# A change to a kernel

A Trainium2 kernel in raw Bass. Each change is traced through the code before it is run; then its result is given, and at the end why.

## The inputs

From the reference program:

~~~python
D_MODEL = 2048
BATCH = 1
SEQ = 256
DEPTH = 1
PLE_DIM = 256
GDN_HEADS = 8
GDN_DK = 128
GDN_DV = 128
GDN_CONV = 4
GDN_CHUNK = 64
MOBA_HEADS = 8
MOBA_DH = 128
MOBA_BLOCK = 256
MOBA_TOPK = 3
MOBA_Q_BLOCK = 64
D_FF = -(-8 * D_MODEL // (3 * 256)) * 256
RMS_EPS = 1e-6
GDN_QK_W = GDN_HEADS * GDN_DK
GDN_V_W = GDN_HEADS * GDN_DV
MOBA_W = MOBA_HEADS * MOBA_DH
MIX_W = GDN_V_W + MOBA_W
IN_SPLITS = (GDN_QK_W, GDN_QK_W, GDN_V_W, GDN_V_W, GDN_HEADS, GDN_HEADS, MOBA_W, MOBA_W, MOBA_W)
IN_W = sum(IN_SPLITS)
CONV_W = 2 * GDN_QK_W + GDN_V_W
kernel_name = "hybrid_gdn_moba_parallel_heads"
_drawn_inputs = setup_inputs
def setup_inputs(seed: int = 0) -> dict:
    key = jax.random.key(seed)
    ks = jax.random.split(key, 20)
    f32 = jnp.float32
    nrm = lambda k, shape, s: jax.random.normal(k, shape, f32) * s
    gain = lambda k, shape: 1.0 + 0.02 * jax.random.normal(k, shape, f32)
    dt = jnp.exp(jax.random.uniform(ks[6], (DEPTH, GDN_HEADS), f32, np.log(1e-3), np.log(1e-1)))
    return {
        "x": jax.random.normal(ks[0], (BATCH, SEQ, D_MODEL), f32),
        "p": jax.random.normal(ks[1], (DEPTH, BATCH, SEQ, PLE_DIM), f32),
        "attn_norm": gain(ks[2], (DEPTH, D_MODEL)),
        "w_in": nrm(ks[3], (DEPTH, D_MODEL, IN_W), D_MODEL ** -0.5),
        "conv_w": nrm(ks[4], (DEPTH, CONV_W, GDN_CONV), GDN_CONV ** -0.5),
        "A_log": jnp.log(jax.random.uniform(ks[5], (DEPTH, GDN_HEADS), f32, 1.0, 16.0)),
        "dt_bias": dt + jnp.log(-jnp.expm1(-dt)),
        "gdn_norm": gain(ks[7], (DEPTH, GDN_DV)),
        "q_norm": gain(ks[8], (DEPTH, MOBA_DH)),
        "k_norm": gain(ks[9], (DEPTH, MOBA_DH)),
        "w_o": nrm(ks[10], (DEPTH, MIX_W, D_MODEL), MIX_W ** -0.5),
        "ffn_norm": gain(ks[11], (DEPTH, D_MODEL)),
        "w_gate": nrm(ks[12], (DEPTH, D_MODEL, D_FF), D_MODEL ** -0.5),
        "w_up": nrm(ks[13], (DEPTH, D_MODEL, D_FF), D_MODEL ** -0.5),
        "w_down": nrm(ks[14], (DEPTH, D_FF, D_MODEL), D_FF ** -0.5),
        "ple_norm": gain(ks[15], (DEPTH, D_MODEL)),
        "w_ple_gate": nrm(ks[16], (DEPTH, D_MODEL, D_MODEL), D_MODEL ** -0.5),
        "w_ple_proj": nrm(ks[17], (DEPTH, PLE_DIM, D_MODEL), PLE_DIM ** -0.5),
    }
def setup_inputs(seed=0):
    import zlib
    import numpy as np
    out = dict(_drawn_inputs(seed))
    spreads = {}
    factors = {'attn_norm': 4.014,
     'gdn_norm': 7.059,
     'q_norm': 8.0,
     'k_norm': 8.0,
     'ffn_norm': 12.793,
     'ple_norm': 200.0,
     'p': 8.0,
     'w_ple_gate': 8.0,
     'w_ple_proj': 8.0}
    for name, (base, spread) in spreads.items():
        noise = np.random.default_rng([zlib.crc32(name.encode()), seed]).standard_normal(out[name].shape)
        drawn = base * np.exp(spread * noise) if base else spread * noise
        out[name] = __import__('jax').numpy.asarray(drawn.astype(out[name].dtype))
    for name, factor in factors.items():
        out[name] = (out[name] * factor).astype(out[name].dtype)
    return out
~~~

## The kernel

This version passes the check below. Parts that the changes do not touch are left out, as marked.

~~~python
from contextlib import ExitStack
import concourse.bass as bass
from concourse import mybir
ALU = mybir.AluOpType
ACT = mybir.ActivationFunctionType
AX_X = mybir.AxisListType.X
F32 = mybir.dt.float32
F32R = mybir.dt.float32r
P = 128
TOK = 256
NT = TOK // P
D = 2048
KT = D // P
CB = 512
FF = 5632
HEADS = 8
HG = 4
PLE = 256
CONV = 4
EPS = 1e-6
BANKS = 4
RING = 4
KU = 2
LEAD = 3
CHAN = 3 * HEADS
C_Z, C_BA, C_MOBA = 3 * HEADS * P, 4 * HEADS * P, 4 * HEADS * P + 2 * HEADS
LEVELS = 7
NEG = -1e30
UPB = KT // KU
U_QKV, B_QKV = 0, 0
U_Z, B_Z = U_QKV + 6 * UPB, 6
U_MIX, B_MIX = U_Z + 2 * UPB, 8
U_WO, B_WO = U_MIX + 6 * UPB, 14
FF_A, FF_B = 6, 5
U_GUA, B_GUA = U_WO + 4 * UPB, 18
U_DA, B_DA = U_GUA + FF_A * 2 * UPB, B_GUA + 2 * FF_A
U_GUB, B_GUB = U_DA + 4 * (FF_A * 4 // KU), B_DA + 4
U_DB, B_DB = U_GUB + FF_B * 2 * UPB, B_GUB + 2 * FF_B
U_PP, B_PP = U_DB + 4 * (FF_B * 4 // KU), B_DB + 4
U_PG, B_PG = U_PP + 4, B_PP + 4
UNITS = U_PG + 4 * UPB
assert not any(u % RING for u in (U_QKV, U_Z, U_MIX, U_WO, U_GUA, U_DA, U_GUB, U_DB, U_PP, U_PG))
QKV_BLOCKS = [(kind, half) for half in range(2) for kind in range(3)]
H2 = P // 2
SPLIT_STEPS = {f"{n}{l}" for n in "YZ" for l in range(1, LEVELS - 1)}
TWO_BANKS = SPLIT_STEPS | {"ct"}
LATER = {"c1": "ct", "c0": "ct", "cs": "ct", "cm": "ct", "o_s": "o", "o_n": "o", "m_sq": "mT", "m_n": "mT", "sx": "sc", "sn": "sc"}
def chunk_steps(b):
    steps = ["q_tok", "k_tok", "gcrow", "v_tok", "rest", "gramQ", "gramA", "rest"]
    for l in range(1, LEVELS - 1):
        steps += [f"Y{l}", f"Z{l}"]
    steps += [f"TT{LEVELS - 2}", f"Y{LEVELS - 1}", "ZT"]
    if b % 2:
        steps += ["ks", "u", "qs", "o", "rest", "o_s", "rest", "o_n", "rest", "ogT"]
    else:
        steps += ["u", "S", "o", "rest", "o_s", "rest", "rest", "o_n", "rest", "ogT"]
    return [(s, b) for s in steps]
def plan():
    first = [("gains", 0), ("x", 0), ("x", 1)]
    gates = {U_QKV + UPB: ("baT", 0), U_QKV + 2 * UPB + 1: ("ba", 0), U_QKV + 2 * UPB + 5: ("gc", 0)}
    at = {u: [[], []] for u in range(UNITS)}
    for g in range(2, KT // 2):
        at[U_QKV + g - 2][1].append(("x", g))
    at[U_QKV + 6][1].append(("taps", 0))
    at[U_QKV + 7][1].append(("gains", 1))
    for n in range(6):
        u = U_QKV + (n + 1) * UPB
        at[u][1].append(("ct", n))
        at[u + 1][1].append(("c1", n))
        at[u + 2][1].append(("c0", n))
        at[u + 3][0].append(("cs", n))
        at[u + 3][1].append(("cm", n))
    at[U_WO + 20][1].append(("p", 0))
    chains = [chunk_steps(0) + chunk_steps(2), chunk_steps(1) + chunk_steps(3)]
    done = [0, 0]
    lag = 2
    m_units = [U_MIX + (1 + j) * UPB + 2 + t for j in range(4) for t in range(NT)]
    conv_units = [U_QKV + n * UPB + j for n in range(4, 7) for j in range(4)]
    for u in range(U_QKV + 3 * UPB + 4, U_WO - 1):
        steps = []
        for c in (1, 0):
            ready = done[c] < len(chains[c]) and (c == 0 or done[0] == len(chains[0]) or done[1] + lag <= done[0])
            if ready and chains[c][done[c]][0] == "rest":
                done[c] += 1
            elif ready and u not in m_units + conv_units:
                steps.insert(0 if steps and steps[0][0] == "gramA" else len(steps), chains[c][done[c]])
                done[c] += 1
        at[u][1] += steps
    assert done == [len(c) for c in chains]
    for j in range(4):
        for t in range(NT):
            u = U_MIX + (1 + j) * UPB + 2 + t
            at[u][1].append(("m_sq", 2 * j + t))
            at[u + 3][1].append(("m_n", 2 * j + t))
            at[u + 6][0].append(("mT", 2 * j + t))
    for i, u in enumerate((U_WO - 11, U_WO - 8, U_WO - 5, U_WO - 2)):
        for k in range(2):
            at[u][k].append(("sc", 2 * i + k))
            at[u + 1][k].append(("sx", 2 * i + k))
            at[u + 2][k].append(("sn", 2 * i + k))
            at[u + 4][k].append(("pT", 2 * i + k))
            at[u + 6][k].append(("pv", 2 * i + k))
    for n in range(4):
        for g in range(2):
            late = (U_PP + 1 + g, U_PP + 3)[n - 2] if n > 1 else 0
            at[U_WO + ((16, 18, 26)[n] if n < 3 else 33 + 2 * g)][g].append(("hA", 2 * n + g))
            at[late or U_DB + FF_B * 8 // KU + 3 + 2 * n][g if n != 2 else 0].append(("hB", 2 * n + g))
    order = first[:]
    for u in range(UNITS):
        order += ([gates[u]] if u in gates else []) + at[u][0] + at[u][1]
    position = {s: n for n, s in enumerate(order)}
    last_read, uses, banks = [-1] * BANKS, [0] * BANKS, {}
    for n, (s, b) in enumerate(order):
        if s not in LATER:
            for key in [(s, b)] + ([(s + "+", b)] if s in TWO_BANKS else []):
                i = BANKS - 1 if (s, b) == ("hA", UPB - 1) else last_read.index(min(last_read))
                banks[key] = i, uses[i]
                uses[i] += 1
                last_read[i] = position[{"ct": ("cs", b), "baT": ("ct", 1)}.get(s, (s, b))]
    banks.update({(s, b): banks[LATER[s], b] for s, b in order if s in LATER})
    return first, at, banks
X_PIECES = ((0, CB // 2), (CB // 2, CB), (CB, 2 * CB), (2 * CB, 3 * CB), (3 * CB, D))
X_PIECE_OF = (0, 1, 2, 2, 3, 3, 4, 4)
LAST_PIECES = ((0, 0, CB), (1, 0, CB // 2), (1, CB // 2, CB))
MIXED = (4, 5, 7)
PLAIN = [g for g in range(UPB) if g not in MIXED]
SEQ = ([("gate", g) for g in PLAIN[:4]] + [("gate", MIXED[0]), ("up", MIXED[0])] + [("gate", g) for g in PLAIN[4:]]
       + [("gate", MIXED[1]), ("up", MIXED[1])] + [("up", PLAIN[0])]
       + [("gate", MIXED[2]), ("up", MIXED[2])] + [("up", g) for g in PLAIN[1:]])
assert len(SEQ) == 2 * UPB
FIRST_SEQ = [("gate", g) for g in PLAIN]
for n, m in enumerate(MIXED):
    FIRST_SEQ += [("gate", m), ("up", m)] + [("up", g) for g in (PLAIN[n:n + 1] if n < len(MIXED) - 1 else PLAIN[n:])]
assert len(FIRST_SEQ) == 2 * UPB
def down_order(n):
    groups = n * 4 // KU
    mixed, plain = (groups - 2, groups - 1), range(groups - 2)
    seq = [(0, g) for g in plain]
    for q, g in enumerate(mixed):
        seq += [(0, g), (1, g)] + [(1, p) for p in (plain[2:] if q else plain[:2])]
    assert len(seq) == 2 * groups
    return seq, mixed, seq.index((1, mixed[-1]))
WO_MIXED = (2, 3)
WO_SEQS = [[(0, 0), (0, 1), (0, 4), (0, 5), (0, 6), (1, 0), (0, 7), (0, 2), (1, 2), (1, 1), (1, 4), (0, 3), (1, 3),
            (1, 5), (1, 6), (1, 7)]]
assert all(sorted(seq) == [(side, g) for side in range(2) for g in range(UPB)] for seq in WO_SEQS)
WO_SEQ = [(m, side, g) for m, seq in enumerate(WO_SEQS) for side, g in seq]
WO_END = [seq.index((1, WO_MIXED[-1])) for seq in WO_SEQS]
FORMS_AT = {U_WO + 2: 0, U_WO + 5: 1}
MIX_WO, MIX_GUA = 0, len(WO_MIXED) * len(WO_SEQS)
MIX_DA = MIX_GUA + FF_A * len(MIXED)
MIX_GUB, MIX_DB = MIX_DA + 4, MIX_DA + 4 + FF_B * len(MIXED)
MIX_PG = MIX_DB + 4
SUMS = 8
PG_MIXED = (4, 5)
PG_PLAIN = [g for g in range(UPB) if g not in PG_MIXED]
PG_SEQ = [(0, g) for g in PG_PLAIN]
for n, m in enumerate(PG_MIXED):
    PG_SEQ += [(0, m), (1, m)] + [(1, g) for g in PG_PLAIN[3 * n:3 * n + 3]]
PG_END = PG_SEQ.index((1, PG_MIXED[-1]))
assert len(PG_SEQ) == 2 * UPB
def build(nc, A):
    FIRST, AT, BANK_OF = plan()
    with ExitStack() as ctx:
        place = [16512]
        def sb(name, shape, dtype=F32, at=None):
            size = 4
            for n in shape[1:]:
                size *= n
            where = place[0] if at is None else at
            if at is None:
                place[0] += (size + 31) // 32 * 32
            return nc.alloc_sbuf_tensor_at(name, shape, dtype, offset=where)
        def sem(name):
            return ctx.enter_context(nc.semaphore(name))
        def bank(name):
            return ctx.enter_context(nc.psum_tensor(name, [P, CB], F32))
        xT_hi = sb("xT_hi", [P, KT, TOK], F32R)
        xT_lo = sb("xT_lo", [P, KT, TOK], F32R)
        raw = [sb(f"raw{i}", [P, KU, CB]) for i in range(RING)]
        w_hi = [sb(f"w_hi{i}", [P, KU, CB], F32R) for i in range(RING)]
        w_lo = [sb(f"w_lo{i}", [P, KU, CB], F32R) for i in range(RING)]
        mix = place[0]
        KIB = 1024
        place[0] += 64 * KIB
        ch = sb("ch", [P, CHAN, TOK], at=mix)
        og_hi = sb("og_hi", [P, HEADS, TOK], F32R, at=mix)
# ... lines 188 to 191 left out
        G = [{n: sb(f"{n}{c}", [P, HG, P], at=mix + (40 + 12 * c + 2 * i) * KIB) for i, n in enumerate(names)}
# ... lines 193 to 257 left out
        NROW = 3 * KT + 3
# ... lines 259 to 267 left out
        G_ATTN, G_FFN, G_PLE, G_GDN, G_Q, G_K = 0, KT, 2 * KT, 3 * KT, 3 * KT + 1, 3 * KT + 2
        G_QS, G_OG = NROW, NROW + 1
# ... lines 270 to 319 left out
        d_ready, d_rounded, xg_ready, form_ready, form_rounded = (
            sem(n) for n in ("d_ready", "d_rounded", "xg_ready", "form_ready", "form_rounded"))
# ... lines 322 to 324 left out
        p1_copied, gate_sum, v_ready, up_sum = (
            sem(n) for n in ("p1_copied", "gate_sum", "v_ready", "up_sum"))
        wo_x, wo_form, wo_rounded, wo_rest, wo_p1, wo_sum = (
            sem(n) for n in ("wo_x", "wo_form", "wo_rounded", "wo_rest", "wo_p1", "wo_sum"))
        pg_mul, out_ready, pg_full = sem("pg_mul"), sem("out_ready"), sem("pg_full")
        pg_parts, pg_sig = sem("pg_parts"), sem("pg_sig")
        def where(step):
            i, use = BANK_OF[step]
            return bg[i], i, use
        def wait_full(eng, step):
            _, i, use = where(step)
            eng.wait_ge(bank_full[i], use + 1)
        def wait_read(eng, step):
            _, i, use = where(step)
            eng.wait_ge(bank_free[i], use + 1)
        def read_out(step, instruction):
            instruction.then_inc(bank_free[where(step)[1]], 1)
        def halves(ap):
            return ap[:, 0:HG * H2].rearrange("p (h n) -> p h n", h=HG)
        def over_heads_half(ap):
            return ap.unsqueeze(1).to_broadcast([P, HG, H2])
        def wait_full_both(eng, step, b):
            wait_full(eng, (step, b))
            wait_full(eng, (step + "+", b))
        def heads(ap):
            return ap.rearrange("p (h n) -> p h n", h=HG)
        def over_cols(ap):
            return ap.unsqueeze(2).to_broadcast([P, HG, P])
        def over_heads(ap):
            return ap.unsqueeze(1).to_broadcast([P, HG, P])
        def wait_block(eng, last_unit):
            eng.wait_ge(unit_used, last_unit + 1)
        def wait_pair_read(eng, block):
            eng.wait_ge(pair_free[block % 2], 2 * (block // 2 + 1))
# ... lines 359 to 369 left out
        def _(sp):
            def load(u, j, w, k, col):
                if not isinstance(u, int) or u >= RING:
                    sp.wait_ge(lo_ready, u - (RING - 1))
                fetch(j, w, k, col)
            def fetch(j, w, k, col):
                sp.dma_start(raw[j % RING][:], w[:, k:k + KU, bass.ds(col, CB)]).then_inc(raw_landed[j % RING], 16)
            def load_x(n):
                cs = slice(*X_PIECES[n])
                sp.dma_start(h[:, :, cs], x_d[:, :, cs]).then_inc(x_landed[n], 16)
# ... lines 380 to 403 left out
            for j, (m, side, g) in enumerate(WO_SEQ):
# ... lines 405 to 409 left out
                else:
                    load(U_WO + j, j, w_o, KU * g, col)
            for b in range(2 * len(WO_SEQS), 4):
                for j in range(UPB):
                    load(U_WO + b * UPB + j, j, w_o, KU * j, b * CB)
            for u0, u1, n, at, mg, md in ((U_GUA, U_DA, FF_A, 0, MIX_GUA, MIX_DA), (U_GUB, U_DB, FF_B, FF_A, MIX_GUB, MIX_DB)):
                def gate_up(i, seq):
                    for j, (side, g) in enumerate(seq):
                        w = w_gate if side == "gate" else w_up
                        if j >= RING and seq[j - RING] in [("gate", m) for m in MIXED]:
                            sp.wait_ge(t34_ready, i * len(MIXED) + (mg + MIXED.index(seq[j - RING][1]) + 1))
                            fetch(j, w, KU * g, i * CB + at * CB)
                        else:
                            load(i * (2 * UPB) + (u0 + j), j, w, KU * g, i * CB + at * CB)
# ... lines 424 to 453 left out
        def _(pool):
            g = nc.gpsimd
            n = 0
            def mask(ins):
                nonlocal n
                n += 1
                ins.then_inc(masks_ready, 1)
                pool.wait_ge(masks_ready, n)
# ... lines 462 to 467 left out
            def rstd(out, mid, ss, scale, eps, done, count):
                g.tensor_scalar(mid, ss, scale, eps, ALU.mult, ALU.add).then_inc(done, 1)
                pool.wait_ge(done, 2 * count + 1)
                g.tensor_tensor(out, mid, half[:, 0:mid.shape[1]], ALU.pow).then_inc(done, 1)
# ... lines 472 to 497 left out
            def post(step, b):
                c, hg = b % 2, b // 2
                B = G[c]
# ... lines 501 to 530 left out
            pool.wait_ge(g_ready, 1)
            for u in range(U_QKV, U_WO + 1):
                for k in range(2):
                    for s in AT[u][k]:
# ... lines 535 to 539 left out
        def _(pe):
            mm, tp = nc.tensor.matmul, nc.tensor.transpose
            def use(u):
                pe.wait_ge(lo_ready, u + 1)
            def k_tile(j, kk, hi, lo, banks, first, last):
                wh, wl = w_hi[j % RING][:, kk, :], w_lo[j % RING][:, kk, :]
                for t in range(NT):
                    ts = slice(t * P, t * P + P)
                    mm(banks[t][:], hi[:, ts], wh, start=first, stop=False)
                    mm(banks[t][:], hi[:, ts], wl, start=False, stop=False)
                    m = mm(banks[t][:], lo[:, ts], wh, start=False, stop=last)
                return m
            def k_tile_ba(k, bk):
                mm(bk[0:4 * HEADS, 0:TOK], wba[:, k, :], xT_hi[:, k, :], start=(k == 0), stop=False)
                return mm(bk[0:2 * HEADS, 0:TOK], wba_hi[:, k, :], xT_lo[:, k, :], start=False, stop=(k == KT - 1))
            def burst(s):
# ... lines 556 to 583 left out
                if step == "gains":
# ... lines 585 to 587 left out
                    else:
                        pe.wait_ge(consts_ready, 1)
                        last = tp(bk[:, 0:KT], row_a[:], ident[0:KT, 0:KT])
                elif step in ("x", "hA", "hB"):
                    if step == "x":
                        pe.wait_ge(x_landed[X_PIECE_OF[b]], 16)
                    elif b % 2 == 0:
                        block = (B_WO if step == "hA" else B_DB) + b // 2
                        wait_pair_read(pe, block)
                        if step == "hA" and b // 4 < len(WO_SEQS):
                            pe.wait_ge(wo_sum, SUMS * (b // 4) + 6)
                        if step == "hB":
                            pe.wait_ge(down_sum, SUMS * (2 if b < 4 else 3) + 6)
                    for kk in range(2):
                        for t in range(NT):
# ... lines 603 to 736 left out
            def warm_up(count):
                for _ in range(count):
                    mm(pair[1][1][:, 0:P], ones[:], ones[:], start=True, stop=True)
# ... lines 740 to 793 left out
            def mixed_in(k):
                if k < HEADS:
                    return og_hi[:, k, :], og_lo[:, k, :]
                return om_hi[:, k - HEADS, :], om_lo[:, k - HEADS, :]
            def product(o, hi, lo, wh, wl, first, last):
                mm(o, hi, wh, start=first, stop=False)
                mm(o, hi, wl, start=False, stop=False)
                return mm(o, lo, wh, start=False, stop=last)
            def w_o_pair(m):
                a0, a1 = slice(0, P), slice(P, TOK)
                seq, begun = WO_SEQS[m], set()
                for j, (side, g) in enumerate(seq):
                    u = U_WO + m * 2 * UPB + j
                    k0, k1 = KU * g, KU * g + 1
                    if j == 0:
# ... lines 809 to 811 left out
                    if g in WO_MIXED:
# ... lines 813 to 822 left out
                        if first and m:
                            for n in range(4):
                                wait_read(pe, ("hA", n))
                            wait_read(pe, ("p", 0))
                        if first and 1 not in begun:
# ... lines 828 to 849 left out
                    for kk in range(KU):
# ... lines 851 to 865 left out
                        for s in AT[u][kk]:
                            burst(s)
            for m in range(len(WO_SEQS)):
                w_o_pair(m)
            straight(U_WO + len(WO_SEQ), B_WO + 2 * len(WO_SEQS), 4 - 2 * len(WO_SEQS), UPB, lambda b, k: mixed_in(k))
            def turn_act():
                for q in range(2):
                    for kk in range(2):
                        for t in range(NT):
                            cs = slice((2 * q + kk) * P, (2 * q + kk + 1) * P)
                            m = tp(bg[2 + q][:, kk * TOK + t * P:kk * TOK + t * P + P], act_s[t][:, cs], ident[:])
                    m.then_inc(ff_full[q], 1)
            def mixed_units(u, j, q, n, turned=None):
                first, last = q == 0, q == len(MIXED) - 1
                g, a0, a1 = MIXED[q], slice(0, P), slice(P, TOK)
                k0, k1 = KU * g, KU * g + 1
                gh, gl = w_hi[j % RING], w_lo[j % RING]
                uh, ul = w_hi[(j + 1) % RING], w_lo[(j + 1) % RING]
                use(u)
                product(bg[0][:], xT_hi[:, k0, a0], xT_lo[:, k0, a0], gh[:, 0, :], gl[:, 0, :], first, last)
                product(pair[0][0][:], xT_hi[:, k1, a0], xT_lo[:, k1, a0], gh[:, 1, :], gl[:, 1, :], False,
                        last).then_inc(unit_used, 1)
                use(u + 1)
                product(pair[1][1][:], xT_hi[:, k0, a1], xT_lo[:, k0, a1], uh[:, 0, :], ul[:, 0, :], first, False)
                product(pair[1][0][:], F_hi[:, q, 1, :], F_lo[:, q, 1, :], uh[:, 1, :], ul[:, 1, :], first,
                        False).then_inc(unit_used, 1)
                pe.wait_ge(t2_lo_ready, n)
                product(bg[1][:], F_hi[:, q, 0, :], F_lo[:, q, 0, :], t_hi[:, 0, :], t_lo[:, 0, :], first, last)
                pe.wait_ge(t34_lo_ready, n)
                product(pair[0][1][:], xT_hi[:, k1, a1], xT_lo[:, k1, a1], t_hi[:, 2, :], t_lo[:, 2, :], False,
                        last)
                if turned is not None:
                    for f in range(2):
                        pe.wait_ge(ff_free[f], turned)
                product(bg[2][:], F_hi[:, q, 2, :], F_lo[:, q, 2, :], t_hi[:, 1, :], t_lo[:, 1, :], first, last).then_inc(t_used, 1)
            def gate_up(i, u0, b0, n0, peeled, m0):
                for j, (side, g) in enumerate(FIRST_SEQ if peeled and n0 == 0 else SEQ):
                    u = i * (2 * UPB) + (u0 + j)
                    if g in MIXED:
                        if side == "up":
                            continue
                        q = MIXED.index(g)
                        if q == 0:
                            pe.wait_ge(pair_free[1], i * 2 + b0)
                            if peeled and n0:
                                pe.wait_ge(down_sum, SUMS + 6)
                            if peeled and n0 == 0:
                                wait_read(pe, ("hA", UPB - 2))
                        if peeled and n0 == 0 and g == UPB - 1:
                            wait_read(pe, ("hA", g))
                        mixed_units(u, j, q, i * len(MIXED) + (m0 + q + 1), None if peeled or q else i + n0)
                        continue
                    use(u)
                    if j == 0:
                        pe.wait_ge(pair_free[0], i * 2 + b0)
                    if peeled and n0 == 0 and side == "gate" and g in (0, UPB - 2):
                        for n in range(6) if g == 0 else (UPB - 2,):
                            wait_read(pe, ("hA", n))
                    for kk in range(KU):
                        k = KU * g + kk
                        wh, wl = w_hi[j % RING][:, kk, :], w_lo[j % RING][:, kk, :]
                        if side == "gate":
                            last = k_tile(j, kk, xT_hi[:, k, :], xT_lo[:, k, :], pair[0], k == 0, False)
                        else:
                            d = KU * PLAIN.index(g) + kk
                            end = d == KU * len(PLAIN) - 1
                            product(pair[1][1][:], xT_hi[:, k, P:TOK], xT_lo[:, k, P:TOK], wh, wl, False, end)
                            last = product(pair[1][0][:], d_hi[:, d, :], d_lo[:, d, :], wh, wl, False, end)
                        if kk == KU - 1:
                            last.then_inc(unit_used, 1)
                        if peeled:
                            for s in AT[u0 + j][kk]:
                                burst(s)
                    if j == 2 and not peeled:
                        pe.wait_ge(pair_free[1], i * 2 + b0)
                        pe.wait_ge(gate_sum, i * 2 + 2 * n0)
                        turn_act()
            def down(ud, bd, n, n0, m0, turn_last):
                seq, dm, _ = down_order(n)
                a0, a1 = slice(0, P), slice(P, TOK)
                for m in range(2):
                    c = m + (2 if n0 else 0)
                    for j, (side, g) in enumerate(seq):
                        u = ud + m * len(seq) + j
                        k0, k1 = KU * g, KU * g + 1
                        if j == 0:
                            pe.wait_ge(pair_free[0], 2 * ((bd + 2 * m) // 2))
                            if m == 0:
                                for q in range(2):
                                    pe.wait_ge(ff_free[q], n0 + n - 1)
                        if g in dm:
                            if side:
                                continue
                            q = dm.index(g)
                            first, last = q == 0, q == 1
                            if first:
                                pe.wait_ge(pair_free[1], 2 * ((bd + 2 * m + 1) // 2))
                                if m == 0:
                                    for t in range(2):
                                        pe.wait_ge(ff_free[t], n0 + n)
                                if m:
                                    pe.wait_ge(down_sum, SUMS * c - 2)
                                if m and n0:
                                    for s in range(4):
# ... lines 970 to 1007 left out
                def turn_last():
                    pe.wait_ge(pair_free[1], bd)
                    pe.wait_ge(gate_sum, 2 * (n0 + n))
                    turn_act()
# ... lines 1012 to 1078 left out
        @block.scalar
        def _(act):
            f = nc.scalar.activation
            act.dma_start(row_a[:], A["attn_norm"][0].rearrange("(k p) -> k p", p=P)).then_inc(attn_landed, 16)
            act.wait_ge(masks_ready, 2)
            f(warm[:], half[:, 0:1], ACT.Square)
            def split(u, j):
                act.wait_ge(raw_landed[j % RING], (u - j % RING) * (16 // RING) + 16)
                if not isinstance(u, int) or u >= RING:
                    act.wait_ge(unit_used, u - (RING - 1))
                f(w_hi[j % RING][:], raw[j % RING][:], ACT.Copy).then_inc(hi_ready, 1)
            def post(step, b, half=None):
                bk, i, use_n = where((step, b))
                bh = heads(bk[:])
                c, hg = b % 2, b // 2
                ts = slice(c * P, c * P + P)
                B = G[c]
                hs = slice(HG * hg, HG * hg + HG)
                s = (step, b)
                if step == "gains" and not b:
                    wait_full(act, s)
                    read_out(s, f(gains[:, 0:KT], bk[:, 0:KT], ACT.Copy))
                    wait_read(act, s)
                elif step == "gains":
                    wait_full(act, s)
                    f(gains[:, KT:NROW], bk[:, 0:NROW - KT], ACT.Copy).then_inc(gain_s, 1)
                    f(gains[:, G_OG:G_OG + 1], bk[:, G_GDN - KT:G_GDN - KT + 1], ACT.Copy,
                      scale=float(P) ** 0.5).then_inc(gain_s, 1)
                    read_out(s, f(gains[:, G_QS:G_QS + 1], bk[:, G_Q - KT:G_Q - KT + 1], ACT.Copy, scale=float(P) ** -0.5))
                    wait_read(act, s)
                    act.wait_ge(gain_s, 2)
                elif step in ("x", "hA", "hB"):
                    col = {"x": G_ATTN, "hA": G_FFN, "hB": G_PLE}[step]
                    wait_full(act, s)
                    if half:
                        act.wait_ge(x1_full, 1)
                    if b in {"hA": MIXED, "hB": PG_MIXED}.get(step, ()):
                        groups = MIXED if step == "hA" else PG_MIXED
                        if b - 1 in groups:
                            wait_read(act, (step, b - 1))
                        elif step == "hB":
                            act.wait_ge(down_sum, 4 * SUMS)
                        for kk in range(2):
                            k = 2 * b + kk
                            f(xg[:, kk, :], bk[:, kk * TOK:(kk + 1) * TOK], ACT.Copy,
                              scale=gains[:, col + k:col + k + 1]).then_inc(xg_ready, 1)
                        q = groups.index(b)
                        c = q if step == "hA" else len(MIXED) + q
                        act.wait_ge(xg_ready, 2 * (c + 1))
                        if step == "hB":
                            f(xT_hi[:, 2 * b:2 * b + 2, :], xg[:], ACT.Copy).then_inc(x_hi, 2)
                            act.wait_ge(form_ready, 4 * (c + 1))
                            f(E_hi[:, q, :, :], F_raw[:], ACT.Copy).then_inc(form_rounded, 1)
                            return
                        f(xT_hi[:, 2 * b, 0:P], xg[:, 0, 0:P], ACT.Copy)
                        f(xT_hi[:, 2 * b + 1, :], xg[:, 1, :], ACT.Copy).then_inc(x_hi, 2)
                        act.wait_ge(form_ready, 4 * q + 1)
                        f(xT_hi[:, 2 * b, P:TOK], F_raw[:, 0, :], ACT.Copy)
                        act.wait_ge(form_ready, 4 * (q + 1))
                        f(F_hi[:, q, :, :], F_raw[:, 1:4, :], ACT.Copy).then_inc(form_rounded, 1)
                        return
                    if step == "hA":
                        f(h1_raw[:], bk[:].rearrange("p (k t n) -> p k t n", k=2, t=NT)[:, :, 1, :], ACT.Copy).then_inc(h1_copied, 1)
                    for kk in (0, 1) if half is None else (half,):
                        k = 2 * b + kk
                        f(xT_hi[:, k, :], (x1_bank if half else bk)[:, kk * TOK:(kk + 1) * TOK], ACT.Copy,
                          scale=gains[:, col + k:col + k + 1]).then_inc(x_hi, 1)
                    if step == "hA":
                        q = PLAIN.index(b)
                        act.wait_ge(d_ready, q + 1)
                        for kk in range(2):
                            k = 2 * b + kk
                            f(d_hi[:, 2 * q + kk, :], d_raw[:, kk, :], ACT.Copy,
                              scale=gains[:, col + k:col + k + 1]).then_inc(d_rounded, 1)
                elif step == "p":
                    wait_full(act, s)
                    f(pT_hi[:].rearrange("p k n -> p (k n)"), bk[:], ACT.Copy).then_inc(p_hi, 1)
                elif step == "taps":
                    wait_full(act, s)
                    read_out(s, f(convw[:].rearrange("p (m j) -> p j m", j=CONV),
                                  bk[:, 0:CHAN * CONV].rearrange("p (j m) -> p j m", j=CONV), ACT.Copy))
                elif step == "baT":
                    wait_full(act, s)
                    read_out(s, f(baT[:], bk[0:4 * HEADS, 0:TOK], ACT.Copy))
                elif step == "ba":
# ... lines 1164 to 1261 left out
            def pp_end(b):
                wait_block(act, U_PP + b)
                for t in range(NT):
                    f(pp[:, t, b * CB:(b + 1) * CB], pair[(B_PP + b) % 2][t][:], ACT.Copy).then_inc(pair_free[(B_PP + b) % 2], 1)
            def x_square(q):
                for n in ((3, 4) if q else (0, 1, 2)):
                    act.wait_ge(x_landed[n], 16)
                cs = slice(q * (D // 2), (q + 1) * (D // 2))
                f(x_junk[:, cs], h[:, 0, cs], ACT.Square, scale=float(D) ** -0.5,
                  accum_out=x_half[0][:, q:q + 1]).then_inc(x_sq[0], 1)
            def split_k(u, k):
                if not k:
                    act.wait_ge(raw_landed[u], 16)
                f(w_hi[u][:, k, :], raw[u][:, k, :], ACT.Copy).then_inc(hi_ready if k else k0_hi, 1)
# ... lines 1276 to 1282 left out
            def qkv_end(n):
                wait_block(act, U_QKV + n * UPB + UPB - 1)
                if n == 0:
                    act.wait_ge(x_rstd, 4)
                for t in range(NT):
                    f(tq[t][:], pair[n % 2][t][:], ACT.Copy, scale=x_rs[:, t:t + 1]).then_inc(pair_free[n % 2], 1)
            def z_end(b):
                wait_block(act, U_Z + (b + 1) * UPB - 1)
                if b:
                    wait_pair_read(act, B_Z + b - 1)
                else:
                    act.wait_ge(conv_done, 12)
                for t in range(NT):
                    f(sq[t][:], pair[(B_Z + b) % 2][t][:], ACT.Sigmoid, scale=x_rs[:, t:t + 1]).then_inc(z_sig, 1)
# ... lines 1297 to 1314 left out
            def mix_end(b):
                wait_block(act, U_MIX + b * UPB + UPB - 1)
                n = B_MIX + b
                for t in range(NT):
                    f(mv[:, t, (b - 4) * CB:(b - 3) * CB], pair[n % 2][t][:], ACT.Copy,
                      scale=x_rs[:, t:t + 1]).then_inc(pair_free[n % 2], 1)
            def res_end(n):
                wait_pair_read(act, B_WO + n)
                for t in range(NT):
                    f(junk[:], h[:, t, n * CB:(n + 1) * CB], ACT.Square, accum_out=h_ss[0][:, t, n:n + 1]).then_inc(h_sq, 1)
                    act.wait_ge(h_sq, 2 * n + t + 1)
            def split_mixed(u, j, n, wo_first, between=None):
                act.wait_ge(t1_ready, n)
                act.wait_ge(unit_used, u - (RING - 1))
                f(w_hi[j % RING][:], raw[j % RING][:], ACT.Copy).then_inc(hi_ready, 1)
                if between:
                    between()
                if not wo_first:
                    act.wait_ge(t_used, n - 1)
                act.wait_ge(t34_ready, n)
                f(t_hi[:, 0, :], t_raw[:, 0, :], ACT.Copy).then_inc(t_hi_ready, 1)
                f(t_hi[:, 1:3, :], t_raw[:, 1:3, :], ACT.Copy).then_inc(t_hi_ready, 1)
            def w_o_forms(q):
                act.wait_ge(wo_form, 4 * (q + 1))
                f(W_hi[:, q, :, :], F_raw[:], ACT.Copy).then_inc(wo_rounded, 1)
            def w_o_first(m):
                act.wait_ge(t_used, MIX_WO + len(WO_MIXED) * (m + 1))
                if m:
                    act.wait_ge(wo_sum, SUMS * m)
                f(v_s[:], bg[0][:], ACT.Copy).then_inc(wo_p1, 1)
            for u in range(U_Z, U_GUA):
                m, side, g = WO_SEQ[u + LEAD - U_WO] if 0 <= u + LEAD - U_WO < len(WO_SEQ) else (0, 0, 0)
                if side and g in WO_MIXED:
                    n = m * len(WO_MIXED) + WO_MIXED.index(g)
# ... lines 1349 to 1354 left out
                if u in FORMS_AT:
                    w_o_forms(FORMS_AT[u])
                m, jj = divmod(u - U_WO, 2 * UPB)
                if 0 <= m < len(WO_SEQS):
                    if jj == WO_END[m]:
                        w_o_first(m)
                    if jj == WO_END[m] + 3:
                        res_end(2 * m)
                if u < U_MIX and (u + 1 - U_Z) % UPB == 0:
                    z_end((u - U_Z) // UPB)
                if U_WO - 2 * UPB <= u < U_WO and (u + 1 - U_MIX) % UPB == 0:
                    mix_end((u - U_MIX) // UPB)
                elif U_WO + UPB <= u and (u - U_WO) % UPB == 2 and (u - U_WO) // UPB - 1 not in range(0, 2 * len(WO_SEQS), 2):
                    res_end((u - U_WO) // UPB - 1)
            def turned(n, kt):
                for q in range(2):
                    act.wait_ge(ff_full[q], n + 1)
                    act.wait_ge(h_rstd, 2)
                    f(actT_hi[:, bass.ds(kt + 2 * q, 2), :], bg[2 + q][:].rearrange("p (k n) -> p k n", k=2),
                      ACT.Copy).then_inc(act_hi_ready, 1)
# ... lines 1375 to 1388 left out
            def res_squares(n):
                wait_pair_read(act, B_DB + n)
                for t in range(NT):
                    f(junk[:], h[:, t, n * CB:(n + 1) * CB], ACT.Square, accum_out=h_ss[1][:, t, n:n + 1]).then_inc(h_sq, 1)
                    act.wait_ge(h_sq, 8 + 2 * n + t + 1)
            def down(ud, n, n0, m0):
                seq, dm, end = down_order(n)
                for j in range(2 * len(seq)):
# ... lines 1397 to 1408 left out
                    if jj == end:
# ... lines 1410 to 1413 left out
                        if c:
                            act.wait_ge(down_sum, SUMS * c)
                        f(v_s[:], bg[0][:], ACT.Copy).then_inc(p1_copied, 1)
                    if n0 and (jj == end + 2 or (jj, m) == (len(seq) - 1, 0)):
# ... lines 1418 to 1489 left out
        def _(dve):
            v = nc.vector
            def split(u, j):
                dve.wait_ge(hi_ready, u + 1)
                v.tensor_tensor(w_lo[j % RING][:], raw[j % RING][:], w_hi[j % RING][:].bitcast(F32),
                                ALU.subtract).then_inc(lo_ready, 1)
            hi_base = {"x": 0, "hA": KT, "hB": 2 * KT}
            def flip(out, tile):
                return v.transpose(out[:].rearrange("p h n -> p (h n)"), tile[:].rearrange("p h n -> p (h n)"))
            def post(step, b, half=None):
# ... lines 1500 to 1503 left out
                B = G[c]
                hs = slice(HG * hg, HG * hg + HG)
                s = (step, b)
                if step in ("x", "hA", "hB"):
                    col = {"x": G_ATTN, "hA": G_FFN, "hB": G_PLE}[step]
                    if b in {"hA": MIXED, "hB": PG_MIXED}.get(step, ()):
                        q = (MIXED if step == "hA" else PG_MIXED).index(b)
                        c = q if step == "hA" else len(MIXED) + q
                        dve.wait_ge(xg_ready, 2 * (c + 1))
                        wait_read(dve, (step, b - 1))
# ... lines 1514 to 1532 left out
                        return
                    if step == "hA":
                        q = PLAIN.index(b)
                        dve.wait_ge(h1_copied, q + 1)
# ... lines 1537 to 1542 left out
                    for kk in (0, 1) if half is None else (half,):
                        k = 2 * b + kk
                        m = v.scalar_tensor_tensor(out=xT_lo[:, k, :], in0=(x1_bank if half else bk)[:, kk * TOK:(kk + 1) * TOK],
                                                   scalar=gains[:, col + k:col + k + 1],
                                                   in1=xT_hi[:, k, :].bitcast(F32), op0=ALU.mult, op1=ALU.subtract)
                    if step == "hA":
                        dve.wait_ge(d_rounded, 2 * (q + 1))
                        for kk in range(2):
# ... lines 1551 to 1738 left out
            def x_square(q):
                for n in ((3, 4) if q else (0, 1, 2)):
                    dve.wait_ge(x_landed[n], 16)
                cs = slice(q * (D // 2), (q + 1) * (D // 2))
                v.tensor_tensor_reduce(x_junk2[:, cs], h[:, 1, cs], h[:, 1, cs], 1.0 / D, 0.0, ALU.mult, ALU.add,
                                       x_half[1][:, q:q + 1]).then_inc(x_sq[1], 1)
            def split_k(u, k):
                dve.wait_ge(hi_ready if k else k0_hi, u + 1)
                v.tensor_tensor(w_lo[u][:, k, :], raw[u][:, k, :], w_hi[u][:, k, :].bitcast(F32),
                                ALU.subtract).then_inc(lo_ready if k else k0_lo, 1)
# ... lines 1749 to 1754 left out
            def z_end(b):
                for t in range(NT):
                    dve.wait_ge(z_sig, 2 * b + t + 1)
                    v.scalar_tensor_tensor(out=zg[:, t, b * CB:(b + 1) * CB], in0=pair[(B_Z + b) % 2][t][:],
                                           scalar=x_rs[:, t:t + 1], in1=sq[t][:], op0=ALU.mult,
                                           op1=ALU.mult).then_inc(pair_free[(B_Z + b) % 2], 1)
# ... lines 1761 to 1775 left out
            def res_end(last_unit, n):
                wait_block(dve, last_unit)
                for t in range(NT):
                    o = h[:, t, n * CB:(n + 1) * CB]
                    v.tensor_tensor(o, o, pair[(B_WO + n) % 2][t][:], ALU.add).then_inc(pair_free[(B_WO + n) % 2], 1)
            def split_mixed(u, j, n, first, between):
                jg, ju = (j - 1) % RING, j % RING
                if first:
                    wait_read(dve, ("hA", UPB - 2))
                dve.wait_ge(lo_ready, u)
                dve.wait_ge(raw_landed[ju], (u - ju) * (16 // RING) + 16)
# ... lines 1787 to 1815 left out
            def w_o_rests(q):
                dve.wait_ge(wo_rounded, q + 1)
                v.tensor_tensor(W_lo[:, q, :, :], F_raw[:], W_hi[:, q, :, :].bitcast(F32), ALU.subtract).then_inc(wo_rest, 1)
            def add(o, a, b, done, sums=None, count=None, op=ALU.add):
                if count:
                    dve.wait_ge(sums, count)
                v.tensor_tensor(o, a, b, op).then_inc(done, 1)
# ... lines 1823 to 1841 left out
            for u in range(U_Z, U_GUA):
                m, side, g = WO_SEQ[u + LEAD - U_WO] if 0 <= u + LEAD - U_WO < len(WO_SEQ) else (0, 0, 0)
                if side and g in WO_MIXED:
                    split_mixed(u + LEAD, u + LEAD, MIX_WO + m * len(WO_MIXED) + WO_MIXED.index(g) + 1, False, None)
# ... lines 1846 to 1854 left out
                if u < U_MIX and (u + 1 - U_Z) % UPB == 0:
                    z_end((u - U_Z) // UPB)
                m, jj = divmod(u - U_WO, 2 * UPB)
                if 0 <= m < len(WO_SEQS):
                    if jj - WO_END[m] in range(3):
                        pair_sums(jj - WO_END[m], m, SUMS * m, wo_sum, wo_p1, m + 1)
                    if jj == 2 * UPB - 1:
                        wait_block(dve, u)
                        pair_sums(3, m, SUMS * m, wo_sum, None, None)
                elif U_WO <= u and (u + 1 - U_WO) % UPB == 0:
                    res_end(u, (u - U_WO) // UPB)
            def turned(n, kt):
                for q in range(2):
                    dve.wait_ge(act_hi_ready, n * 2 + (q + 1))
                    ks = bass.ds(kt + 2 * q, 2)
                    v.tensor_tensor(actT_lo[:, ks, :], bg[2 + q][:].rearrange("p (k n) -> p k n", k=2),
                                    actT_hi[:, ks, :].bitcast(F32), ALU.subtract).then_inc(ff_free[q], 1)
# ... lines 1872 to 1892 left out
            def down(ud, n, n0, m0):
                seq, dm, end = down_order(n)
                for j in range(2 * len(seq)):
# ... lines 1896 to 1908 left out
                    if jj in (end, end + 1, end + 2):
                        pair_sums(jj - end, m, SUMS * c, down_sum, p1_copied, (FF_A + FF_B if n0 else FF_A) + c + 1)
                    if jj == len(seq) - 1:
                        wait_block(dve, ud + j)
                        pair_sums(3, m, SUMS * c, down_sum, None, None)
            def gate_up(i, u0, b0, n0, peeled, m0):
                seq = FIRST_SEQ if peeled and n0 == 0 else SEQ
# ... lines 1916 to 1959 left out
            def finish(b, gate, done, count):
                pieces = LAST_PIECES if b == 3 else ((0, 0, CB), (1, 0, CB))
                for i, (t, lo, up) in enumerate(pieces):
                    cs = slice(b * CB + lo, b * CB + up)
                    dve.wait_ge(done, count + i + 1)
                    v.tensor_tensor(gate[t][:, lo:up], gate[t][:, lo:up], pp[:, t, cs], ALU.mult).then_inc(pg_mul, 1)
                    dve.wait_ge(pg_mul, 2 * b + i + 1)
                    v.tensor_tensor(h[:, t, cs], h[:, t, cs], gate[t][:, lo:up], ALU.add).then_inc(out_ready, 1)
# ... lines 1968 to 2002 left out
_INS = ["x", "p", "attn_norm", "w_in", "conv_w", "A_log", "dt_bias", "gdn_norm", "q_norm", "k_norm",
        "w_o", "ffn_norm", "w_gate", "w_up", "w_down", "ple_norm", "w_ple_gate", "w_ple_proj"]
def kernel(**inputs):
# ... lines 2006 to 2011 left out
    for name in _INS:
        a = _np.ascontiguousarray(inputs[name])
        arrays[f"in_{name}_dram"] = a
        args[name] = nc.dram_tensor(f"in_{name}_dram", a.shape, _mybir.dt.from_np(a.dtype), kind="ExternalInput").ap()
    args["out"] = nc.dram_tensor("out_0_dram", (1, TOK, D), _mybir.dt.float32, kind="ExternalOutput").ap()
# ... lines 2017 to 2020 left out
~~~

## The check

Each version is built for the chip and then run in the instruction-level simulator with its race detector on. The run must end, and the outputs must be finite and agree with the reference within bounds. A version can fail by a data race, a semaphore race, a deadlock, NaN or inf, wrong values, a read of memory that it has not written, or a refusal by the build. The simulator fills memory that was never written with NaN and refuses most reads of bytes that still belong to an earlier tile.

## Change 1, to the kernel above

~~~diff
--- before.py
+++ after.py
@@ -103,7 +103,7 @@
     for n in range(4):
         for g in range(2):
             late = (U_PP + 1 + g, U_PP + 3)[n - 2] if n > 1 else 0
-            at[U_WO + ((16, 18, 26)[n] if n < 3 else 33 + 2 * g)][g].append(("hA", 2 * n + g))
+            at[U_WO + ((16, 18, 30)[n] if n < 3 else 33 + 2 * g)][g].append(("hA", 2 * n + g))
             at[late or U_DB + FF_B * 8 // KU + 3 + 2 * n][g if n != 2 else 0].append(("hB", 2 * n + g))
     order = first[:]
     for u in range(UNITS):
@@ -142,6 +142,8 @@
     return seq, mixed, seq.index((1, mixed[-1]))
 WO_MIXED = (2, 3)
 WO_SEQS = [[(0, 0), (0, 1), (0, 4), (0, 5), (0, 6), (1, 0), (0, 7), (0, 2), (1, 2), (1, 1), (1, 4), (0, 3), (1, 3),
+            (1, 5), (1, 6), (1, 7)],
+           [(0, 0), (0, 1), (0, 4), (0, 5), (0, 6), (0, 7), (0, 2), (1, 2), (1, 0), (1, 1), (0, 3), (1, 3), (1, 4),
             (1, 5), (1, 6), (1, 7)]]
 assert all(sorted(seq) == [(side, g) for side in range(2) for g in range(UPB)] for seq in WO_SEQS)
 WO_SEQ = [(m, side, g) for m, seq in enumerate(WO_SEQS) for side, g in seq]
@@ -910,7 +912,8 @@
                             if peeled and n0:
                                 pe.wait_ge(down_sum, SUMS + 6)
                             if peeled and n0 == 0:
-                                wait_read(pe, ("hA", UPB - 2))
+                                for n in (4, 5, UPB - 2):
+                                    wait_read(pe, ("hA", n))
                         if peeled and n0 == 0 and g == UPB - 1:
                             wait_read(pe, ("hA", g))
                         mixed_units(u, j, q, i * len(MIXED) + (m0 + q + 1), None if peeled or q else i + n0)
@@ -919,7 +922,7 @@
                     if j == 0:
                         pe.wait_ge(pair_free[0], i * 2 + b0)
                     if peeled and n0 == 0 and side == "gate" and g in (0, UPB - 2):
-                        for n in range(6) if g == 0 else (UPB - 2,):
+                        for n in range(4) if g == 0 else (UPB - 2,):
                             wait_read(pe, ("hA", n))
                     for kk in range(KU):
                         k = KU * g + kk
~~~

### Trace

1. Hunks in order.
 - `plan`: bursts (hA,4) and (hA,5) move from U_WO+26 to U_WO+30. This touches the `bg` banks.
 - `WO_SEQS` gains a second list, so `WO_SEQ` is 32 long and `MIX_GUA` becomes 4. This touches `pair`, `bg[0..3]`, t buffers, `wo_sum`, `wo_p1`, `t_used`.
 - PE `gate_up`, first mixed group: waits for hA 4, 5, 6 instead of 6 alone.
 - PE `gate_up`, first gate: waits for hA 0..3 instead of 0..5.

2. Unit arithmetic. UPB is 8, so the second list covers units 16..31. Its sixteen entries are (0,0),(0,1),(0,4),(0,5),(0,6),(0,7),(0,2),(1,2),(1,0),(1,1),(0,3),(1,3),(1,4)..(1,7); each side holds 0..7 once, so the assertion holds. Mixed units are 6/7 and 10/11, adjacent as `split_mixed` needs (`jg, ju = (j-1) % RING, j % RING`): units 22/23 use slots 2/3, and 26/27 likewise. `straight` and the last SP loop get count 4-4 = 0, and both are ranges.

3. Are any bursts skipped because mixed units bypass AT? Bursts sit at 16 (jj 0), 18 (jj 2), 20 (jj 4) and 30 (jj 14), all plain units. The old 26 would be jj 10, a mixed unit; the move to 30 avoids it. Units 33 and 35 are gates 1 and 3 of `FIRST_SEQ`, also plain.

4. Does the bank plan change? Only hA 4/5 move, from 26 to 30, and nothing else lies between them. The order, and therefore each `(bank, use)`, is identical.

5. Do mixed accumulators in `bg[0..3]` collide with bursts? The first mixed unit of m=1 is jj 6. Before it PE runs `if first and m: for n in range(4): wait_read(pe, ("hA", n))` and `wait_read(pe, ("p", 0))`. Every burst issued by then (16, 18, 20) is thus read. The next is hA 4 at unit 30: b//4 = 1 < 2 now, so it waits `wo_sum` >= 8+6 = 14, plus pair_free[0] >= 2*(16//2+1) = 18. hA 6 waits 14 also and pair_free[1] >= 18.

6. Can wo_sum 14 arrive while PE stands in unit 30? `WO_END[1]` is 11, so DVE calls `pair_sums` 0, 1, 2 at units 27, 28, 29. At unit 29 it first handles split 32; ACT asks there for unit_used >= 29, which units 0..28 give. ACT `w_o_first(1)` at 27 waits t_used >= 4 and wo_sum >= 8; the fourth mixed group is unit 27, and sum 8 comes from `pair_sums(2, 0, ...)` at DVE unit 14. `wo_p1` then reaches 2 = m+1. No cycle appears in these waits. The body of `pair_sums` is left out; the wait of 6 for pair 0 uses the same relation.

7. Does side 1 begin correctly, given that (1,2) precedes (1,0)? In the old list (1,0) came first. PE has `if first and 1 not in begun`, which now runs. Its body is partly left out, but the branch serves this case.

8. Are ACT squares complete? `res_end(2)` runs at jj 14, unit 30, after block 2 is added at 27 and 28. The `elif` excludes 0 and 2, so block 1 runs at unit 18. The h_sq counts 2*n+t+1 stay in order 0, 1, 2. Block 3 would be unit 34, outside this loop before and after. DVE's final `pair_sums(3,...)` at unit 31 replaces `res_end`.

9. Posts of hA 4/5. ACT post 4 waits form_ready; DVE post 4 waits xg_ready and read of hA 3, long finished. ACT post 5 waits read of hA 4, and DVE handles 4 first. PE issues both bursts in one unit, so neither awaits a later unit.

10. Do the moved waits leave xT unguarded? First sequence gates: 0, 1, 2, 3, 6, then mixed 4, 5, 7. Groups 0..3 are covered by `range(4)`; gate 6 waits for UPB-2 = 6; mixed 4 comes at j 5 after 4, 5, 6; group 7 waits for itself. `F_hi[:, 0]` is first used there, and bg[0] is first written there, with hA 4, 5, 6 read.

11. Counters with MIX_GUA = 4: PE n for the first FFN group is m0+q+1 with m0 from the constant, if hidden callers use it as SP does. w_o contributes 4 t_used increments, consistent. pair_free for U_GUA needs b0 = 18; blocks 14 and 16 bring pair_free[0] to 18.

12. Storage question: W_hi and W_lo must now live until unit 27, while hA 0..3 posts write xT and d buffers from unit 16. The placement lines are left out. No printed line shows an overlap; this stays open without evidence of fault.

13. Weighing: printed waits scale with m, and each shifted guard precedes its first use. The riskiest new access is the hA 4 burst into a bank shared with mixed sums, closed by `pe.wait_ge(wo_sum, SUMS * (b // 4) + 6)`. The forecast is a pass, with residual doubt on step 12 and the hidden parts.

Verdict before the run: it passes the check (chance of passing: 80 in 100).

### Result

The version failed with a data race.

~~~text
RaceCondition: Single-core race (core 0)
WRITE(xg_124) without proper synchronization with prior op READ(v_s_120) which is DVE instruction #619, but this WRITE is only synchronized with DVE instructions through #617.
Prior Instruction I-10440 : DVE TensorTensor wait:S[wo_sum]>=13 out=[dt.float32@h_102_set+1536:[[4096, 128], [1, 512]]] in=[dt.float32@h_102_set+1536:[[4096, 128], [1, 512]], dt.float32@v_s_120_set:[[512, 128], [1, 512]]] op=AluOpType.add  update:S[wo_sum]++1
Current Instruction I-8113 : ACT Activation wait:S[bank_full0]>=53 out=[dt.float32@xg_124_set:[[512, 128], [1, 256]]] in=[dt.float32@bg0_set:[[512, 128], [1, 256]], 0, dt.float32@gains_154_set+24:[[53, 128], [1, 1]], 0] func=ActivationFunctionType.Copy  update:S[xg_ready]++1
~~~

## Trying a fix

ACT's bank_full0-gated activation writes `xg`, likely in hA 4's post. It follows DVE only through #617, while #619 still reads `v_s` for token 0 of block 3 (`h` offset 1536, wait wo_sum >= 13). The two buffers likely share bytes. Making `WO_SEQS` two lists puts those sums beside the post; PE's 8+6 = 14 leaves two of the sixteen sums uncounted. `xg` needs all 16, as first-group hB needs `4 * SUMS`. That wait alone at unit 30 risks a deadlock if the last sums come from `pair_sums(3, ...)` at unit 31: DVE's hA 4 post waits `xg_ready`, and likely precedes it. Moving the bursts to plain unit 32 puts both posts behind all sums, and before the first mixed unit 37. Earlier plain units cannot supply this order.

~~~diff
--- before.py
+++ after.py
@@ -104,5 +104,5 @@
         for g in range(2):
             late = (U_PP + 1 + g, U_PP + 3)[n - 2] if n > 1 else 0
-            at[U_WO + ((16, 18, 30)[n] if n < 3 else 33 + 2 * g)][g].append(("hA", 2 * n + g))
+            at[U_WO + ((16, 18, 32)[n] if n < 3 else 33 + 2 * g)][g].append(("hA", 2 * n + g))
             at[late or U_DB + FF_B * 8 // KU + 3 + 2 * n][g if n != 2 else 0].append(("hB", 2 * n + g))
     order = first[:]
@@ -1122,4 +1122,6 @@
                         elif step == "hB":
                             act.wait_ge(down_sum, 4 * SUMS)
+                        else:
+                            act.wait_ge(wo_sum, SUMS * len(WO_SEQS))
                         for kk in range(2):
                             k = 2 * b + kk
~~~

The wait for 16 orders every sum of both w_o pairs before the `xg` write. DVE reaches all 16 in its w_o loop, before a post from unit 32, so no cycle should arise. Burst order, and with it each bank and use, stays the same, and PE still waits for hA 4, 5 and 6 before its first mixed group. The risk is that the left-out gate_up loops treat unit 32 specially, or that another shared buffer shows a second race. Chance of passing: 70 in 100.

The patched version passed the check.

The run confirms that nothing else fails with both hunks in; the patched version was not run on a chip. The wait for 16 is the cure. The move to unit 32 gives up the change's unit 30, and it rests on a guess about left-out post and sum lines. "Earlier plain units cannot supply this order" is not shown. Nor is it shown that `xg` needs all 16: the message asks only for an order after #619, which may be the fifteenth sum. The move by itself can put only DVE's post behind all sums, by DVE's program order; ACT's post gets that order from the wait. Group 7 meets the new wait too, where it adds nothing new.

## Why change 1 failed

The rule that decides the case comes from the message: a write must be ordered after the completion of the earlier reader of its bytes, and a lower count does not show that. The reader's own increment comes after the fourteenth, so it is the fifteenth or sixteenth.

Before the change, block 2 came from `res_end` at unit 23. Its `pair_free` increments followed all eight sums of the one pair, complete at unit 14. The burst's wait for 18 on `pair_free[0]` therefore stood behind the `v_s` reads as well.

A chip would be exposed too. The Trainium skill's page "Trainium Architecture — The Big Picture" calls engines independent and unsynchronised access to the same memory a real hazard; block 3 could receive scaled hA data. That corruption was not run.

The trace in hindsight. Step 9 fell short. It listed waits for hA 4 and checked only that none blocked. It never asked who last used `xg`, although for b = 4 the test `if b - 1 in groups` is false and the hA branch had no wait there. Step 6 asked only whether 14 can arrive. Step 13 went wrong in taking the wait for it as closing the riskiest access. The count 14 is the one on which the burst reuses its bank, but SUMS is 8 and the total is 16.

The printed hB branch was the clue: its bursts wait for 2 or 3 times SUMS plus 6, yet ACT adds `act.wait_ge(down_sum, 4 * SUMS)` before its first `xg` write. The patched version gives hA the matching wait.

Step 12 looked for overlaps among `W_hi`, `W_lo`, `xT` and `d` only, and passed over `xg` and `v_s`.

To carry over. When a peeled schedule is extended to a further pair, recheck each scratch write against the increment of the last new sum that reads its bytes, not against the partial count that frees its input. If a sibling branch waits for the full total before the same write, ask why this branch does not.
